# A change to a kernel

A Trainium2 kernel in raw Bass. Each change is traced through the code before it is run; then its result is given, and at the end why.

## The inputs

From the reference program:

~~~python
D_MODEL = 1024
BATCH = 1
SEQ = 512
DEPTH = 1
DEC_BATCH = 8
DEC_SEQ = 8
PAST_LEN = 4096
PAGE_SIZE = 128
D_MIX = D_MODEL
D_A = D_MIX // 2
D_B = D_MIX - D_A
DH_A = 128
H_A = D_A // DH_A
DH_B = 64
H_B = D_B // DH_B
CONV_W = 4
CHUNK = 64
R_DECAY = 64
R_AAA = 64
R_GATE = 128
D_A_IN = 4 * D_A + 2 * H_A
D_B_IN = 3 * D_B + R_DECAY + R_AAA + R_GATE
D_IN = D_A_IN + D_B_IN
N_EXPERTS = 16
N_GROUPS = 4
EXPERTS_PER_GROUP = N_EXPERTS // N_GROUPS
TOP_K = 2
D_EXP = 512
ALPHA = (2 * DEPTH) ** 0.25
BETA = (8 * DEPTH) ** -0.25
LN_EPS = 1e-5
GN_EPS_A = 1e-6
GN_EPS_B = 64e-5
kernel_name = 'hybrid_mlstm_rwkv7_moe_step'
_drawn_inputs = setup_inputs
def setup_inputs(seed: int = 0) -> dict:
    key = jax.random.key(seed)
    ks = iter(jax.random.split(key, 48))
    f32 = jnp.float32
    nrm = lambda shape, s=1.0: jax.random.normal(next(ks), shape, f32) * s
    return {
        'x_prompt': nrm((BATCH, SEQ, D_MODEL)),
        'x_sample': nrm((DEC_BATCH, DEC_SEQ, D_MODEL)),
        'state_mlstm_C': nrm((DEPTH, DEC_BATCH, H_A, DH_A, DH_A), 0.1),
        'state_mlstm_n': nrm((DEPTH, DEC_BATCH, H_A, DH_A), 0.1),
        'state_mlstm_m': nrm((DEPTH, DEC_BATCH, H_A)),
        'state_mlstm_conv': nrm((DEPTH, DEC_BATCH, CONV_W - 1, 2 * D_A)),
        'state_rwkv_S': nrm((DEPTH, DEC_BATCH, H_B, DH_B, DH_B), 0.1),
        'state_rwkv_shift': nrm((DEPTH, DEC_BATCH, D_B_IN)),
        'ln0_g': 1.0 + nrm((D_MODEL,), 0.02),
        'ln0_b': nrm((D_MODEL,), 0.02),
        'w_in': nrm((DEPTH, D_MODEL, D_IN), D_MODEL ** -0.5),
        'conv_w': nrm((DEPTH, CONV_W, 2 * D_A), CONV_W ** -0.5),
        'conv_b': nrm((DEPTH, 2 * D_A), 0.02),
        'b_i': nrm((DEPTH, H_A), 0.1),
        'b_f': 3.0 + nrm((DEPTH, H_A), 0.5),
        'gn_a_g': 1.0 + nrm((DEPTH, D_A), 0.02),
        'mu_shift': jax.random.uniform(next(ks), (DEPTH, D_B_IN), f32),
        'w0': jax.random.uniform(next(ks), (DEPTH, D_B), f32, minval=-4.0, maxval=0.0),
        'w2': nrm((DEPTH, R_DECAY, D_B), 0.5 * R_DECAY ** -0.5),
        'a0': nrm((DEPTH, D_B), 0.1),
        'a2': nrm((DEPTH, R_AAA, D_B), 0.5 * R_AAA ** -0.5),
        'g2': nrm((DEPTH, R_GATE, D_B), R_GATE ** -0.5),
        'k_k': 1.0 + nrm((DEPTH, D_B), 0.1),
        'k_a': 1.0 + nrm((DEPTH, D_B), 0.1),
        'r_k': nrm((DEPTH, H_B, DH_B), 0.1),
        'lnx_g': 1.0 + nrm((DEPTH, D_B), 0.02),
        'lnx_b': nrm((DEPTH, D_B), 0.02),
        'w_out': nrm((DEPTH, D_MIX, D_MODEL), BETA * D_MIX ** -0.5),
        'ln1_g': 1.0 + nrm((DEPTH, D_MODEL), 0.02),
        'ln1_b': nrm((DEPTH, D_MODEL), 0.02),
        'w_router': nrm((D_MODEL, N_EXPERTS), D_MODEL ** -0.5),
        'b_router': nrm((N_EXPERTS,), 0.01),
        'we_gate': nrm((DEPTH, N_EXPERTS, D_MODEL, D_EXP), D_MODEL ** -0.5),
        'we_up': nrm((DEPTH, N_EXPERTS, D_MODEL, D_EXP), D_MODEL ** -0.5),
        'we_down': nrm((DEPTH, N_EXPERTS, D_EXP, D_MODEL), BETA * D_EXP ** -0.5),
        'ln2_g': 1.0 + nrm((DEPTH, D_MODEL), 0.02),
        'ln2_b': nrm((DEPTH, D_MODEL), 0.02),
    }
def setup_inputs(seed=0):
    import zlib
    import numpy as np
    out = dict(_drawn_inputs(seed))
    spreads = {}
    factors = {'gn_a_g': 5.922, 'lnx_g': 8.0, 'lnx_b': 16.962, 'ln2_g': 8.645, 'ln2_b': 7.896}
    for name, (base, spread) in spreads.items():
        noise = np.random.default_rng([zlib.crc32(name.encode()), seed]).standard_normal(out[name].shape)
        drawn = base * np.exp(spread * noise) if base else spread * noise
        out[name] = jnp.asarray(drawn.astype(out[name].dtype))
    for name, factor in factors.items():
        out[name] = (out[name] * factor).astype(out[name].dtype)
    return out
~~~

## The kernel

This version passes the check below. Parts that the changes do not touch are left out, as marked.

~~~python
from contextlib import ExitStack
import math
import numpy as np
import concourse.bass as bass
import concourse.mybir as mybir
from concourse.alu_op_type import AluOpType as ALU
F32 = mybir.dt.float32
BF16 = mybir.dt.bfloat16
U32 = mybir.dt.uint32
ACT = mybir.ActivationFunctionType
AX = mybir.AxisListType
D, SEQ, NB, LS = 1024, 512, 8, 8
NS = NB * LS
N = SEQ + NS
TILES = SEQ // 128 + 1
PT = TILES - 1
KD = D // 128
DA, DB = 512, 512
HA, DHA = 4, 128
HB, DHB = 8, 64
NJ = DB // 128
DA_IN = 4 * DA + 2 * HA
NE, EG, NG, DE = 16, 4, 4, 512
# ... lines 24 to 27 left out
CAP = 128
SCRATCH = {"x_kept": (N, D), "x1_rows": (N, D), "y_slots": (NE * CAP, D)}
def rows(i):
    return 128 if i < PT else NS
def cols(i):
    return slice(128 * i, 128 * i + rows(i))
def build(nc, dr, stage=9):
    with ExitStack() as ctx:
# ... lines 36 to 38 left out
        bank = [ctx.enter_context(nc.psum_tensor(f"bank{i}", [128, 512], F32)) for i in range(8)]
        ends = {}
        class Region:
            def __init__(self, at, size):
                self.at, self.end = at, at + size
            def __call__(self, *dims):
                n = int(np.prod(dims))
                ap = arena[:, self.at:self.at + n]
                self.at += n
                assert self.at <= self.end, (self.at, self.end)
                if len(dims) == 2:
                    ap = ap.rearrange("p (a b) -> p a b", a=dims[0])
                if len(dims) == 3:
                    ap = ap.rearrange("p (a b c) -> p a b c", a=dims[0], b=dims[1])
                return ap
        KEEP, T1, T2 = 26800, 13300, 10800
        keep = Region(0, KEEP)
# ... lines 56 to 65 left out
        seqmask = keep(NB)
# ... lines 67 to 74 left out
        arr = keep(NJ, 2, N)
# ... lines 76 to 112 left out
        g = Region(t1_after_raw + N + DB + 585 + 14 * 128, T1)
        LI, LF, bb, mm, d0, d1, wsr, emt, ta_, tb_ = (g(N) for _ in range(10))
        m0r, mprev, blast, mlast, wold = g(8), g(12), g(12), g(12), g(12)
        gbias, gtok, gw = keep(8), keep(TILES, 8), g(8, 8)
        assert g.at <= KEEP + T1
        b = Region(t1_after_raw, T1 - 1208)
        zc, th = b(604), b(604)
        qT, kT = [b(N) for _ in range(2)], [b(N) for _ in range(2)]
        qt = b(N)
# ... lines 122 to 128 left out
        c = Region(KEEP, T1)
        xwm = c.at
        X = [c(4, 128) for _ in range(2)]
        W = [c(4, 128) for _ in range(2)]
        MT = [c(4, 128) for _ in range(2)]
        kppad = [Region(xwm + 1024 * w, 1024)(2, NB, 64) for w in range(2)]
        zt = Region(xwm + 2048, 512)(NJ, 2, NS)
        kpt = [c(2, DB) for _ in range(2)]
# ... lines 137 to 141 left out
        ssum, sqs = c(HB), c(HB)
        t2 = Region(KEEP + T1, T2)
        xT = t2(KD, N)
        NW = 5
        wring = t2(NW, KD, 128)
        vext = arena[:, 53200 - TILES * HA * 129:].rearrange("p (i h c) -> p i h c", i=TILES, h=HA)
        assert t2.at <= 53200 - TILES * HA * 129
        c = Region(KEEP + T1, T2)
        G = [c(2, HB, 256) for _ in range(2)]
        Y = [c(HB, 128) for _ in range(2)]
        SsT = Region(arr_off(G[1]), 4096)(NJ, NB, 128)
        o = Region(KEEP, T1)
        xln = o(TILES, D)
# ... lines 155 to 161 stand in the diff
        gmax, gsum, gtop = e(TILES, NG), e(TILES, NG), e(TILES, NG)
        t80a, t80b, brr = e(TILES, NE), e(TILES, NE), e(NE)
        one5, slotA, slotB, gA, gB = (e(TILES) for _ in range(5))
# ... lines 165 to 174 stand in the diff
        xs = [e(D) for _ in range(2)]
        xsT = [e(KD, CAP) for _ in range(2)]
        NF = DE // 128
        hsl, hid = e(2, CAP), e(NF, CAP)
        wexp = []
        for at in (KEEP + T1, arr_off(arr)):
# ... lines 181 to 187 stand in the diff
        e = Region(arr_off(hg), TILES * D)
        dhid = e(NF, N)
        dw = wexp[1]
        class Sems(dict):
            def __missing__(self, name):
                self[name] = ctx.enter_context(nc.semaphore(name))
                return self[name]
        q_ = Sems()
# ... lines 196 to 203 stand in the diff
            return 2 + 5 * j + what
        def wcol(n):
            j, what = divmod(n - 2, 5)
# ... lines 207 to 221 left out
        def LV(i):
            return 7 if i < PT else 3
        def ix(i, l, q):
# ... lines 225 to 230 stand in the diff
            return ("Z", "U", "O", "G")[l - (1 if i < PT else 0)] if i and 0 <= l - (1 if i < PT else 0) < 4 else None
        MU, CWR, CBR, KKR, KAR, W0R, A0R, RKR = 0, 14, 46, 54, 58, 62, 66, 70
        HW0, HA0, OMKA = 0, 4, 8
# ... lines 234 to 238 left out
        def sa(ap):
            return ap[:, SEQ:N].rearrange("p (b t) -> p b t", b=NB)
        def wide(ap, n):
            return ap.unsqueeze(2).to_broadcast([ap.shape[0], ap.shape[1], n])
        @block.sync
        def _(sp):
            for k, (name, at) in enumerate((("mu_shift", MU), ("conv_w", CWR), ("conv_b", CBR), ("k_k", KKR),
# ... lines 246 to 248 left out
                sp.dma_start(prow[at:at + n, :], flat(src, n)).then_inc(q_["prm_loaded"], 16)
            for i in range(TILES):
                src = dr["x_prompt"][0, 128 * i:128 * i + 128, :] if i < PT else dr["x_sample"].rearrange("b t d -> (b t) d")
                sp.dma_start(x[0:rows(i), i, :], src).then_inc(x_loaded[i], 16)
                if i == 0:
                    for ap, name in ((ln_g, "ln0_g"), (ln_b, "ln0_b")):
                        sp.dma_start(ap, brow(dr[name], D)).then_inc(q_["ln0_loaded"], 16)
# ... lines 256 to 296 left out
            for h in range(HB):
# ... lines 298 to 301 left out
            sp.dma_start(wout, dr["w_out"][0].rearrange("(k p) c -> p k c", p=128)).then_inc(q_["wout_loaded"], 16)
            sp.wait_ge(q_["ps_ready"], 1)
            store(dr["p_S"][0, 0].rearrange("(j h) v k -> (h v) j k", h=2), pS)
            for h in range(HB):
                sp.wait_ge(q_["ss_read"], h + 1)
# ... lines 307 to 310 left out
            for i in range(TILES):
                sp.dma_start(xln[0:rows(i), i, :], dr["x_kept"][128 * i:128 * i + rows(i), :]).then_inc(q_["x_back"], 16)
            for ap, src, w in ((l1g, dr["ln1_g"][0], D), (l1b, dr["ln1_b"][0], D), (l2g, dr["ln2_g"][0], D), (l2b, dr["ln2_b"][0], D), (brr, dr["b_router"], NE)):
                sp.dma_start(ap, brow(src, w)).then_inc(q_["x_back"], 16)
            sp.dma_start(wrt, dr["w_router"].rearrange("(k p) c -> p k c", p=128)).then_inc(q_["x_back"], 16)
            for i in range(TILES):
                sp.wait_ge(q_["ln1_done"], i + 1)
                sp.dma_start(dr["x1_rows"][128 * i:128 * i + rows(i), :], xln[0:rows(i), i, :]).then_inc(q_["x1_stored"], 16)
            sp.wait_ge(q_["mix_projected"], TILES)
            def expert_w(e_, p_):
                wg, wu, wd = wexp[p_]
                for w, name in ((wg, "we_gate"), (wu, "we_up")):
                    sp.dma_start(w, dr[name][0, bass.ds(e_, 1)].rearrange("a (k p) c -> p (a k) c", p=128)).then_inc(wgu_loaded[p_], 16)
                return lambda: sp.dma_start(wd, dr["we_down"][0, bass.ds(e_, 1)].rearrange("a (k p) c -> p (a k) c", p=128)).then_inc(wd_loaded[p_], 16)
            expert_w(0, 0)()
            expert_w(1, 1)()
            with sp.Fori(0, NE // 2 - 1) as it:
                for p_ in range(2):
                    sp.wait_ge(q_["hidden"], 4 * it + 2 * p_ + 2)
# ... lines 330 to 338 stand in the diff
                with sp.Fori(0, NE) as it:
                    sp.wait_ge(q_["all_down"], TILES * it)
                    for w, name in zip(dw, ("we_gate", "we_up", "we_down")):
                        sp.dma_start(w, dr[name][0, bass.ds(it, 1)].rearrange("a (k p) c -> p (a k) c", p=128)).then_inc(q_["all_w"], 16)
            for i in range(TILES):
                sp.wait_ge(q_["y_ready"], i + 1)
                dst = dr["y_prompt"][0, 128 * i:128 * i + 128, :] if i < PT else dr["y_sample"].rearrange("b t d -> (b t) d")
                store(dst, xln[0:rows(i), i, :])
# ... lines 347 to 349 left out
        def _(pool):
            step = [0]
            def link(ins):
                step[0] += 1
                ins.then_inc(q_["pool_step"], 1)
                pool.wait_ge(q_["pool_step"], step[0])
# ... lines 356 to 365 left out
            link(pool.memset(resets[:, SEQ:N:LS], 0.0))
# ... lines 367 to 375 left out
            link(pool.memset(seqmask, 1.0))
            keep_where(seqmask, [[-LS, NB]], 0, 1)
            keep_where(seqmask, [[LS, NB]], LS - 1, -1)
# ... lines 379 to 447 left out
            for i in range(TILES):
# ... lines 449 to 451 left out
                for w, src in enumerate((nbeta, kap)):
                    if i < PT:
                        ins = pool.tensor_tensor(ktmp[:, w, :, :], src[:, :, cols(i)], wide(ec[:, :, i], 128), ALU.mult)
# ... lines 455 to 458 left out
                for l in range(LV(i)):
                    for q in range(2):
# ... lines 461 to 467 left out
                        pool.tensor_tensor(MT[q][0:n, :, 0:n], G[i % 2][0:n, 0, 4 * q:4 * q + 4, 0:n],
                                           lvl[0:n, l, 0:n].unsqueeze(1).to_broadcast([n, 4, n]), ALU.mult).then_inc(q_["mt_ready"], 1)
# ... lines 470 to 475 left out
            for h in range(HB):
                if h == 0:
# ... lines 478 to 487 stand in the diff
                if e_ >= 2:
                    pool.wait_ge(q_["xs_turned"], e_ - 1)
                else:
                    pool.wait_ge(q_["routed"], 1)
                pool.indirect_dma_start(out=xs[e_ % 2], out_offset=None, in_=dr["x1_rows"], in_offset=bass.IndirectOffsetOnAxis(ap=idxu[:, e_ % NE:e_ % NE + 1], axis=0)).then_inc(xs_loaded[e_ % 2], 16)
            pool.wait_ge(q_["y_stored"], 16 * NE)
# ... lines 494 to 503 stand in the diff
            def link(ins):
                step[0] += 1
                ins.then_inc(q_["act_step"], 1)
                act.wait_ge(q_["act_step"], step[0])
            act.wait_ge(q_["x_moments"], 1)
            act.activation(rstd, mv[:, :, 1], ACT.Sqrt).then_inc(q_["x_std"], 1)
            for i in range(TILES):
                act.wait_ge(q_["x_turned"], i + 1)
                for q in range(2):
                    v = bank[2 * (i % 2) + q].rearrange("p (a b) -> p a b", a=4)[:, :, 0:rows(i)]
                    ins = act.copy(xT[:, 4 * q:4 * q + 4, cols(i)], v)
                ins.then_inc(q_["xt_ready"], 1)
            def to_raw(n):
# ... lines 517 to 525 left out
                if n < 22:
                    sv = rw[:, 513:585].rearrange("p (b t) -> p b t", b=NB)
                    act.copy(sv[:, :, 0], shiftc[:, shift_tile(n), :])
                    act.copy(rw[:, 1:513], A[:, :])
                    act.copy(sv[:, :, 1:9], B[:, 0:NS].rearrange("p (b t) -> p b t", b=NB)).then_inc(q_["slot_read"], 1)
                else:
                    sv = rw[:, 515:603].rearrange("p (b t) -> p b t", b=NB)
                    c = 4 * ((n - 22) % 2) + (n - 22) // 2
                    if k < 16:
                        act.copy(rw[:, 0:3], resets[:, 0:SEQ:128][:, 0:3])
                    act.copy(sv[:, :, 0:3], convc[:, c, :].rearrange("p (b w) -> p b w", b=NB))
                    act.copy(rw[:, 3:515], A[:, :])
                    act.copy(sv[:, :, 3:11], B[:, 0:NS].rearrange("p (b t) -> p b t", b=NB)).then_inc(q_["slot_read"], 1)
# ... lines 539 to 553 left out
            act.copy(woldb, bank[5][:, 64:112].rearrange("p (h c) -> p h c", h=HA)).then_inc(q_["gate_exps"], 1)
# ... lines 555 to 563 left out
            def post(j):
# ... lines 565 to 568 left out
                act.copy(vtok[0:NS, PT, 128 * j:128 * j + 128], bank[7][0:NS, 128:256]).then_inc(q_["post_read"], 1)
            def to_heads(j, what):
# ... lines 571 to 573 left out
                if what == MV:
                    act.copy(vext[:, 0:PT, j, 0:128], A)
                    act.copy(vext[0:NS, PT, j, 0:128], B).then_inc(q_["slot_read"], 1)
# ... lines 577 to 581 left out
            for j in range(NJ):
# ... lines 583 to 599 left out
                act.activation(nrm[:, SEQ:N], bank[5][:, 0:NS], ACT.Sqrt).then_inc(q_["norms"], 1)
# ... lines 601 to 606 left out
            def unit(h):
# ... lines 608 to 637 left out
                act.copy(hh[0:NS, PT, :], bank[5][0:NS, 129:258]).then_inc(q_["num_read"], 1)
# ... lines 639 to 650 left out
            def recur(i, what):
# ... lines 652 to 654 left out
                if what == "Z":
                    act.wait_ge(q_["z_projected"], i + 1)
                    act.copy(Zs[0:n], bank[6][0:n, :]).then_inc(q_["z_read"], 1)
                if what == "O":
                    act.wait_ge(q_["o_projected"], i + 1)
                    act.copy(hg[0:n, i, DA:D], bank[6 if i < PT else 4][0:n, :]).then_inc(q_["o_read"], 1)
# ... lines 661 to 663 left out
            for i in range(TILES):
# ... lines 665 to 668 left out
                for w in range(2):
                    ins = act.copy(kpt[i % 2][0:n, w, :], bank[2 + w][0:n, :])
                ins.then_inc(q_["kt_read"], 1)
                for l in range(LV(i)):
                    for q in range(2):
                        if l:
                            hi, lo = block_of(n, l)
                            act.wait_ge(q_["w_projected"], ix(i, l, q) + 1)
                            act.copy(W[q][hi, :, lo], bank[q][hi, :].rearrange("p (h t) -> p h t", h=4)[:, :, lo]).then_inc(q_["w_read"], 1)
                    recur(i - 1, hooks(i, l))
            recur(PT - 1, "G")
            for j in range(NJ):
                act.wait_ge(q_["st_turned"], j + 1)
                act.wait_ge(q_["sst_zero"], 1)
                act.copy(SsT[0:64, j, :, 0:64], bank[2 * (j % 2)][0:64, :].rearrange("p (b v) -> p b v", b=NB))
                act.copy(SsT[64:128, j, :, 64:128], bank[2 * (j % 2) + 1][64:128, :].rearrange("p (b v) -> p b v", b=NB)).then_inc(q_["st_read"], 1)
            act.wait_ge(q_["zt_projected"], 1)
            act.copy(zt, bank[6].rearrange("p (j v t) -> p j v t", j=NJ, v=2)).then_inc(q_["zt_ready"], 1)
# ... lines 687 to 705 stand in the diff
                act.wait_ge(q_["x1_in_psum"], i + 1)
                for q in range(2):
                    v = bank[4 + 2 * (i % 2) + q].rearrange("p (a b) -> p a b", a=4)[:, :, 0:n]
                    ins = act.copy(x1T[:, 4 * q:4 * q + 4, cols(i)], v)
# ... lines 710 to 712 left out
            def xs_copy(e_, p_):
                act.wait_ge(q_["xs_turned"], e_ + 1)
                for q in range(2):
                    ins = act.copy(xsT[p_][:, 4 * q:4 * q + 4, :], bank[6 + q].rearrange("p (k c) -> p k c", k=4))
                ins.then_inc(q_["xst_ready"], 1)
            xs_copy(0, 0)
            with act.Fori(0, NE // 2) as it:
                for p_ in range(2):
# ... lines 721 to 725 left out
                    act.wait_ge(q_["down"], 2 * it + p_ + 1)
                    act.wait_ge(q_["y_stored"], 32 * it + 16 * p_)
                    act.copy(ysb[0][:, 0:512], bank[4][:, :])
# ... lines 729 to 737 stand in the diff
                    for q in range(2):
                        v = bank[6 + q].rearrange("p (a b) -> p a b", a=4)[:, :, 0:n]
                        ins = act.copy(dxT[:, 4 * q:4 * q + 4, cols(i)], v)
                    ins.then_inc(q_["all_xt"], 1)
                with act.Fori(0, NE) as it:
                    for f in range(NF):
# ... lines 744 to 746 left out
                        act.activation(dhs[:, SEQ:N], bank[1][:, 0:NS], ACT.Silu).then_inc(q_["all_silu"], 1)
# ... lines 748 to 750 left out
        def _(dve):
            step = [0]
            def link(ins):
                step[0] += 1
                ins.then_inc(q_["dve_step"], 1)
                dve.wait_ge(q_["dve_step"], step[0])
# ... lines 757 to 797 left out
            def gate_rows():
# ... lines 799 to 808 left out
                dve.tensor_copy(LF[R, SEQ:N], bank[5][R, NS:2 * NS]).then_inc(q_["gate_steps"], 1)
# ... lines 810 to 988 left out
            def recur(i, what):
# ... lines 990 to 1004 left out
                if what == "G":
                    dve.wait_ge(q_["o_read"], i + 1)
# ... lines 1007 to 1024 left out
            for i in range(TILES):
# ... lines 1026 to 1029 left out
                for s_ in range(4):
                    q, w = s_ // 2, s_ % 2
                    dve.wait_ge(q_["grams"], 4 * i + s_ + 1)
                    for odd in range(2):
                        src = bank[2 * (s_ % 3) + odd][0:n, :].rearrange("p (h v t) -> p h v t", h=2, v=2)[:, :, :, 0:n]
                        dst = G[i % 2][0:n, w, 4 * q + odd:4 * q + 4:2, :].rearrange("p h (v t) -> p h v t", v=2)[:, :, :, 0:n]
                        ins = dve.tensor_tensor(dst, src, tri[0:n].unsqueeze(1).to_broadcast([n, 2, 2, n]), ALU.mult)
                    ins.then_inc(q_["gram_read"], 1)
                for l in range(LV(i)):
                    for q in range(2):
                        k = ix(i, l, q)
                        Yq = Y[i % 2][0:n, 4 * q:4 * q + 4, 0:n]
                        if l == 0:
                            idn = ident[0:n, 0:n].unsqueeze(1).to_broadcast([n, 4, n])
# ... lines 1044 to 1060 left out
            for h2 in range(2):
                r = slice(64 * h2, 64 * h2 + 64)
                ins = dve.tensor_copy(pS[r], bank[5][r, 0:256].rearrange("p (j k) -> p j k", j=NJ))
# ... lines 1064 to 1073 stand in the diff
                    ins = dve.bn_stats(out=st2[0:n, q, :], in_=y[:, 512 * q:512 * q + 512])
                link(ins)
                link(dve.bn_aggr(out=mv[0:n, 0, :], in_=st2[0:n]))
                dve.tensor_scalar(mv[0:n, 0, 1:2], mv[0:n, 0, 1:2], 1e-5, None, ALU.add).then_inc(q_["ln_moments"], 1)
                dve.wait_ge(q_["ln_std"], stat)
                link(dve.reciprocal(rstd[0:n, 0:1], rstd[0:n, 0:1]))
                link(dve.tensor_scalar(y, y, mv[0:n, 0, 0:1], rstd[0:n, 0:1], ALU.subtract, ALU.mult))
            dve.wait_ge(q_["x_back"], 16 * (TILES + 6))
            for i in range(TILES):
                n = rows(i)
                y = xln[0:n, i, :]
# ... lines 1085 to 1091 left out
                norm_rows(y, n, i + 1)
                link(dve.tensor_tensor(y, y, l1g[0:n], ALU.mult))
                dve.tensor_tensor(y, y, l1b[0:n], ALU.add).then_inc(q_["ln1_done"], 1)
# ... lines 1095 to 1097 left out
            lv = bank[4][:, 0:TILES * NE].rearrange("p (i e) -> p i e", i=TILES)
# ... lines 1099 to 1101 left out
            dve.tensor_tensor(probs, probs, wide(one5, NE), ALU.subtract).then_inc(q_["routing"], 1)
# ... lines 1103 to 1105 left out
            link(dve.tensor_tensor(probs, probs, wide(one5, NE), ALU.mult))
            link(dve.tensor_tensor(sl, probs, brr.unsqueeze(1).to_broadcast([128, TILES, NE]), ALU.add))
# ... lines 1108 to 1111 left out
            def first_of(dst, src, top, scratch):
                link(dve.tensor_tensor(grp(dst), grp(src), wide(f1(top), EG), ALU.is_ge))
                for k in range(1, EG):
                    link(dve.tensor_reduce(f1(scratch), grp(dst)[:, :, 0:k], AX.X, ALU.max))
                    link(dve.scalar_tensor_tensor(out=grp(dst)[:, :, k], in0=f1(scratch), scalar=0.0, in1=grp(dst)[:, :, k], op0=ALU.is_equal, op1=ALU.mult))
            link(dve.tensor_reduce(f1(gmax), grp(sl), AX.X, ALU.max))
            first_of(t80a, sl, gmax, gsum)
            link(dve.scalar_tensor_tensor(out=t80b, in0=t80a, scalar=NEG, in1=sl, op0=ALU.mult, op1=ALU.add))
            link(dve.tensor_reduce(f1(gsum), grp(t80b), AX.X, ALU.max))
            link(dve.tensor_tensor(gmax, gmax, gsum, ALU.add))
            link(dve.tensor_copy(f1(gtop), f1(gsum)))
            first_of(gate, t80b, gtop, gsum)
# ... lines 1124 to 1126 left out
            for k in range(1, NG):
                link(dve.tensor_reduce(one5, gtop[:, :, 0:k], AX.X, ALU.max))
                link(dve.scalar_tensor_tensor(out=gtop[:, :, k], in0=one5, scalar=0.0, in1=gtop[:, :, k], op0=ALU.is_equal, op1=ALU.mult))
# ... lines 1130 to 1136 left out
            link(dve.tensor_tensor(gate, gate, wide(one5, NE), ALU.mult))
            dve.wait_ge(q_["routed"], 2)
            rk = bank[5][:, 0:TILES * NE].rearrange("p (i e) -> p i e", i=TILES)
            link(dve.tensor_reduce(flagf, bank[5][:, TILES * NE:TILES * NE + NE], AX.X, ALU.max))
            dve.tensor_scalar(flagu, flagf, CAP + 0.5, None, ALU.is_gt)
            link(dve.scalar_tensor_tensor(out=inb, in0=rk, scalar=CAP - 0.5, in1=s01, op0=ALU.is_lt, op1=ALU.mult))
# ... lines 1143 to 1153 stand in the diff
            dve.tensor_tensor(idxu, idxf, iv[:, :, 0], ALU.add).then_inc(q_["routing"], 1)
            link(dve.tensor_reduce(slotA, sl, AX.X, ALU.max))
            link(dve.tensor_reduce(slotB, sl, AX.X, ALU.add))
            link(dve.tensor_tensor(slotB, slotB, slotA, ALU.subtract))
            link(dve.tensor_tensor(t80a, sl, wide(slotA, NE), ALU.is_equal))
            link(dve.tensor_tensor(t80a, t80a, inb, ALU.mult))
            link(dve.tensor_tensor(t80b, inb, t80a, ALU.subtract))
            link(dve.tensor_tensor(t80a, t80a, gate, ALU.mult))
            link(dve.tensor_tensor(t80b, t80b, gate, ALU.mult))
            link(dve.tensor_reduce(gA, t80a, AX.X, ALU.add))
            link(dve.tensor_reduce(gB, t80b, AX.X, ALU.add))
            dve.tensor_scalar(slotAu, slotA, -1.0, 0.0, ALU.add, ALU.max)
            dve.tensor_scalar(slotBu, slotB, -1.0, 0.0, ALU.add, ALU.max).then_inc(q_["slots_ready"], 1)
# ... lines 1167 to 1170 left out
            for i in range(TILES):
                n = rows(i)
                ins = dve.tensor_scalar(xln[0:n, i, :], xln[0:n, i, :], ALPHA, None, ALU.mult)
            link(ins)
            with dve.Fori(0, NE // 2) as it:
                for p_ in range(2):
                    for hf in range(2):
# ... lines 1178 to 1192 stand in the diff
                    dve.wait_ge(q_["all_gate"], it + 1)
                    for f in range(NF):
                        dve.wait_ge(q_["all_silu"], NF * it + f + 1)
                        dve.tensor_tensor(dhid[:, f, 0:SEQ], dhs[:, 0:SEQ], bank[2][:, :], ALU.mult)
                        dve.tensor_tensor(dhid[:, f, SEQ:N], dhs[:, SEQ:N], bank[3][:, 0:NS], ALU.mult).then_inc(q_["all_hid"], 1)
                    for i in range(TILES):
                        n = rows(i)
                        dve.wait_ge(q_["all_down"], TILES * it + i + 1)
                        for q in range(2):
                            yq = xln[0:n, i, 512 * q:512 * q + 512]
# ... lines 1203 to 1214 stand in the diff
            pe.wait_ge(q_["prm_loaded"], 128)
            pe.wait_ge(q_["hist_loaded"], 48)
# ... lines 1217 to 1222 left out
            for i in range(TILES):
# ... lines 1224 to 1227 left out
                for k in range(KD):
# ... lines 1229 to 1232 left out
            for i in range(TILES):
                for k in range(KD):
                    ins = pe.matmul(bank[7][0:rows(i), 8 * i:8 * i + 8], xT[:, k, cols(i)], gw[:, k, :], start=k == 0, stop=k == KD - 1)
            ins.then_inc(q_["gates_on_pe"], 1)
            def slot(n):
# ... lines 1238 to 1242 left out
                if 2 <= n < 22 and (n - 2) % 5 in (MV, MO):
                    for i in range(TILES):
                        dst = A[:, 128 * i:128 * i + 128] if i < PT else B[0:NS, 0:128]
                        for k in range(KD):
                            ins = pe.matmul(dst, xT[:, k, cols(i)], w[:, k, :], start=k == 0, stop=k == KD - 1)
                else:
                    for k in range(KD):
                        pe.matmul(A[:, :], w[:, k, :], xT[:, k, 0:SEQ], start=k == 0, stop=k == KD - 1)
                        ins = pe.matmul(B[:, 0:NS], w[:, k, :], xT[:, k, SEQ:N], start=k == 0, stop=k == KD - 1)
                ins.then_inc(q_["slot_projected"], 1)
            def both(A, B, lhs, rhs):
                pe.matmul(A, lhs, rhs[:, 0:SEQ], start=True, stop=True)
                return pe.matmul(B, lhs, rhs[:, SEQ:N], start=True, stop=True)
# ... lines 1256 to 1372 left out
            def recur(i, what):
# ... lines 1374 to 1379 left out
                if what == "Z" and i < PT:
                    if i:
                        pe.wait_ge(q_["state"], i)
                        pe.wait_ge(q_["o_read"], i)
# ... lines 1384 to 1425 left out
                if what == "G":
                    if i < PT:
                        pe.wait_ge(q_["state"], i + 1)
                    pe.matmul(bank[7][0:n, :], sgl[:, cols(i)], g2w, start=True, stop=True).then_inc(q_["g_projected"], 1)
            for i in range(TILES):
# ... lines 1431 to 1438 left out
                for s_ in range(4):
                    q, w = s_ // 2, s_ % 2
                    if s_ == 1:
                        pe.wait_ge(q_["kt_read"], i + 1)
# ... lines 1443 to 1475 left out
            pe.wait_ge(q_["sst_loaded"], 16 * HB)
# ... lines 1477 to 1485 left out
            for h in range(HB):
# ... lines 1487 to 1490 left out
            pe.wait_ge(q_["o_read"], PT)
# ... lines 1492 to 1494 left out
            pe.wait_ge(q_["sst_scaled"], 1)
            for h in range(HB):
# ... lines 1497 to 1502 stand in the diff
                for b in range(NB):
                    pe.matmul(dst[r, 64 * b:64 * b + 64], SsT[:, j, b, r], ident[:, r], start=b == 0, stop=False, skip_group_check=True)
                pe.matmul(dst[r, :], vtok[0:NS, PT, H], kppad[h % 2][0:NS, 1], start=False, stop=False, skip_group_check=True)
# ... lines 1506 to 1531 stand in the diff
                if i >= 2:
                    pe.wait_ge(q_["x1_turned"], i - 1)
                else:
                    pe.wait_ge(q_["ht_ready"], TILES)
                for k in range(KD):
                    ins = pe.transpose(bank[4 + 2 * (i % 2) + k // 4][:, 128 * (k % 4):128 * (k % 4) + n], xln[0:n, i, 128 * k:128 * k + 128], ident[0:n, 0:n])
                ins.then_inc(q_["x1_in_psum"], 1)
            pe.wait_ge(q_["x1_turned"], TILES)
            for i in range(TILES):
                for k in range(KD):
                    ins = pe.matmul(bank[4][0:rows(i), NE * i:NE * i + NE], x1T[:, k, cols(i)], wrt[:, k, :], start=k == 0, stop=k == KD - 1)
            ins.then_inc(q_["routed"], 1)
            pe.wait_ge(q_["routing"], 2)
            for i in range(TILES):
                for i2 in range(i + 1):
                    pe.matmul(bank[5][:, NE * i:NE * i + NE], ones if i2 < i else tri_p[:, 0, :], s01[:, i2, :], start=i2 == 0, stop=i2 == i)
            for i in range(TILES):
                ins = pe.matmul(bank[5][:, NE * TILES:NE * TILES + NE], ones, s01[:, i, :], start=i == 0, stop=i == PT)
            ins.then_inc(q_["routed"], 1)
# ... lines 1551 to 1557 stand in the diff
                pe.wait_ge(xs_loaded[p_], 8 * (e_ - p_) + 16)
                for k in range(KD):
                    ins = pe.transpose(bank[6 + k // 4][:, 128 * (k % 4):128 * (k % 4) + CAP], xs[p_][:, 128 * k:128 * k + 128], ident)
                ins.then_inc(q_["xs_turned"], 1)
            turn(0, 0)
            with pe.Fori(0, NE // 2) as it:
                for p_ in range(2):
# ... lines 1565 to 1567 left out
                    for hf in range(2):
                        dst = bank[2 * p_ + hf]
                        for g_, w in enumerate((wg, wu)):
                            for f2 in range(2):
                                f = 2 * hf + f2
                                for k in range(KD):
                                    ins = pe.matmul(dst[:, 256 * g_ + 128 * f2:256 * g_ + 128 * f2 + CAP], w[:, k, 128 * f:128 * f + 128], xsT[p_][:, k, :], start=k == 0, stop=k == KD - 1)
# ... lines 1575 to 1581 left out
                    for f in range(NF):
                        if f % 2 == 0:
                            pe.wait_ge(q_["hid_ready"], 4 * it + 2 * p_ + f // 2 + 1)
                        for q in range(2):
                            ins = pe.matmul(bank[4 + q][0:CAP, :], hid[:, f, :], wd[:, f, 512 * q:512 * q + 512], start=f == 0, stop=f == NF - 1)
                    ins.then_inc(q_["down"], 1)
            over = pe.value_load(flagu[0:1, 0:1], min_val=0, max_val=1)
            with pe.If(over):
                for i in range(TILES):
# ... lines 1591 to 1594 left out
                    for k in range(KD):
# ... lines 1596 to 1624 left out
def arr_off(ap):
    return ap.offset
# ... lines 1627 to 1639 left out
    arrays, dr = {}, {}
    for name in INS:
        arrays[name] = np.ascontiguousarray(inputs[name])
        dr[name] = nc.dram_tensor(name, arrays[name].shape, F32, kind="ExternalInput").ap()
    for name, shape in OUTS:
        dr[name] = nc.dram_tensor(name, shape, F32, kind="ExternalOutput").ap()
    for name, shape in SCRATCH.items():
        dr[name] = nc.dram_tensor(name, shape, F32, kind="Internal").ap()
# ... lines 1648 to 1650 left out
~~~

## The check

Each version is built for the chip and then run in the instruction-level simulator with its race detector on. The run must end, and the outputs must be finite and agree with the reference within bounds. A version can fail by a data race, a semaphore race, a deadlock, NaN or inf, wrong values, a read of memory that it has not written, or a refusal by the build. The simulator fills memory that was never written with NaN and refuses most reads of bytes that still belong to an earlier tile.

## Change 1, to the kernel above

~~~diff
--- before.py
+++ after.py
@@ -155,7 +155,7 @@
         l1g, l1b, l2g, l2b = o(D), o(D), o(D), o(D)
         wrt = o(KD, NE)
         wout = arena[:, arr_off(arr):arr_off(arr) + KD * D].rearrange("p (a b) -> p a b", a=KD)
-        hT = Region(arr_off(arr) + KD * D, KD * N)(KD, N)
+        hT = [Region(at, 4 * N)(4, N) for at in (KEEP + T1, 53200 - 4 * N)]
         x1T = Region(arr_off(hg), TILES * D)(KD, N)
         e = Region(o.at, KEEP + T1 - o.at)
         probs, sl, gate, s01, inb = (e(TILES, NE) for _ in range(5))
@@ -165,10 +165,11 @@
         slotAu, slotBu = (e(TILES).bitcast(U32) for _ in range(2))
         idxf, idxu, flagf, flagu = e(NE), e(NE).bitcast(U32), e(1), e(1).bitcast(U32)
         slot0 = keep(NE)
-        places = keep(CAP)
+        places = keep(CAP // 2).bitcast(BF16)
         ones = keep(128)
         tokid = keep(TILES).bitcast(BF16).rearrange("p (i c) -> p i c", c=2)
-        onehot = [e(NE * CAP // 2).bitcast(BF16).rearrange("p (e c) -> p e c", e=NE) for _ in range(1)]
+        ranks = e(TILES * NE // 2).bitcast(BF16).rearrange("p (i e) -> p i e", i=TILES)
+        onehot = [w(NE * CAP // 2).bitcast(BF16).rearrange("p (e c) -> p e c", e=NE) for w in (e, Region(arr_off(l1g), D), Region(arr_off(l1b), D))]
         e = Region(arr_off(l1g), 2 * D)
         ysb = [e(D) for _ in range(2)]
         e = Region(arr_off(hg), TILES * D)
@@ -181,7 +182,7 @@
             w = Region(at, 12288)
             wexp.append((w(KD, DE), w(KD, DE), w(NF, D)))
         e = Region(arr_off(arr), 12288)
-        ya = [(e(D), e(D)) for _ in range(2)]
+        ya = [(e(D), e(D)) for _ in range(TILES)]
         e = Region(KEEP + T1, 12288)
         dx, dxT = e(TILES, D), e(KD, N)
         dhs, dgc = e(N), e(TILES)
@@ -196,8 +197,8 @@
         x_loaded = [q_[f"x_loaded{i}"] for i in range(TILES)]
         w_loaded = [q_[f"w_loaded{i}"] for i in range(NW)]
         wgu_loaded, wd_loaded = w_loaded[0:2], w_loaded[2:4]
-        xs_loaded = [q_[f"rows_gathered{i}"] for i in range(2)]
-        ya_loaded = xs_loaded
+        ya_loaded = [q_[f"rows_gathered{i}"] for i in range(TILES)]
+        xs_loaded = ya_loaded[0:2]
         block = ctx.enter_context(nc.Block())
         R_, K_, MV, V_, MO = range(5)
         def slot_of(j, what):
@@ -225,6 +226,9 @@
             return 14 * i + 2 * l + q
         def ix2(i, l, q):
             return 12 * i + 2 * (l - 1) + q
+        def spread(eng, h, w):
+            return eng.tensor_tensor(kppad[h % 2][0:NS, w], kpt[PT % 2][0:NS, w, 64 * h:64 * h + 64].unsqueeze(1).to_broadcast([NS, NB, 64]),
+                                     seqmask[0:NS].unsqueeze(2).to_broadcast([NS, NB, 64]), ALU.mult)
         def block_of(n, l):
             return (slice(64, 128), slice(0, 64)) if l == 6 else (slice(0, n), slice(0, n))
         def hooks(i, l):
@@ -330,9 +334,10 @@
                     down = expert_w(2 * it + 2 + p_, p_)
                     sp.wait_ge(q_["down"], 2 * it + p_ + 1)
                     down()
-            sp.wait_ge(q_["combined"], TILES)
+            sp.wait_ge(q_["slots_ready"], 1)
             over = sp.value_load(flagu[0:1, 0:1], min_val=0, max_val=1)
             with sp.If(over):
+                sp.wait_ge(q_["combined"], TILES)
                 sp.wait_ge(q_["down"], NE)
                 for i in range(TILES):
                     sp.dma_start(dx[0:rows(i), i, :], dr["x1_rows"][128 * i:128 * i + rows(i), :]).then_inc(q_["all_x"], 16)
@@ -478,10 +483,7 @@
                     pool.wait_ge(q_["kt_read"], TILES)
                 if h >= 2:
                     pool.wait_ge(q_["ss_projected"], h - 1)
-                for w in range(2):
-                    ins = pool.tensor_tensor(kppad[h % 2][0:NS, w], kpt[PT % 2][0:NS, w, 64 * h:64 * h + 64].unsqueeze(1).to_broadcast([NS, NB, 64]),
-                                             seqmask[0:NS].unsqueeze(2).to_broadcast([NS, NB, 64]), ALU.mult)
-                ins.then_inc(q_["kp_spread"], 1)
+                spread(pool, h, 1).then_inc(q_["kp_spread"], 1)
             pool.wait_ge(q_["routing"], 3)
             pool.wait_ge(q_["x1_stored"], 16 * TILES)
             for e_ in range(NE + 1):
@@ -494,10 +496,8 @@
             pool.wait_ge(q_["slots_ready"], 1)
             for i in range(TILES):
                 n = rows(i)
-                if i >= 2:
-                    pool.wait_ge(q_["combined"], i - 1)
-                for dst, ix_ in zip(ya[i % 2], (slotAu, slotBu)):
-                    pool.indirect_dma_start(out=dst[0:n], out_offset=None, in_=dr["y_slots"], in_offset=bass.IndirectOffsetOnAxis(ap=ix_[0:n, i:i + 1], axis=0)).then_inc(ya_loaded[i % 2], 16)
+                for dst, ix_ in zip(ya[i], (slotAu, slotBu)):
+                    pool.indirect_dma_start(out=dst[0:n], out_offset=None, in_=dr["y_slots"], in_offset=bass.IndirectOffsetOnAxis(ap=ix_[0:n, i:i + 1], axis=0)).then_inc(ya_loaded[i], 16)
         @block.scalar
         def _(act):
             step = [0]
@@ -687,19 +687,23 @@
             recur(PT, "Z")
             recur(PT, "O")
             recur(PT, "G")
-            for i in range(TILES):
+            def h_copy(i):
                 n = rows(i)
                 act.wait_ge(q_["h_turned"], i + 1)
                 if i == 0:
                     act.wait_ge(q_["ss_projected"], HB)
                 for q in range(2):
                     v = bank[4 + 2 * (i % 2) + q].rearrange("p (a b) -> p a b", a=4)[:, :, 0:n]
-                    ins = act.copy(hT[:, 4 * q:4 * q + 4, cols(i)], v)
+                    ins = act.copy(hT[q][:, :, cols(i)], v)
                 ins.then_inc(q_["ht_ready"], 1)
             def row_std(stat, n):
                 act.wait_ge(q_["ln_moments"], stat)
                 act.activation(rstd[0:n, 0:1], mv[0:n, 0, 1:2], ACT.Sqrt).then_inc(q_["ln_std"], 1)
-            for i in range(TILES):
+            h_copy(0)
+            h_copy(1)
+            for i in range(TILES):
+                if i + 2 < TILES:
+                    h_copy(i + 2)
                 row_std(i + 1, rows(i))
             for i in range(TILES):
                 n = rows(i)
@@ -729,9 +733,10 @@
                     act.copy(ysb[0][:, 512:1024], bank[5][:, :]).then_inc(q_["y_slots_ready"], 1)
                     act.wait_ge(q_["y_slots_ready"], 2 * it + p_ + 1)
                     act.dma_start(dr["y_slots"].rearrange("(e c) d -> e c d", c=CAP)[bass.ds(2 * it + p_, 1)].rearrange("a c d -> (a c) d"), ysb[0]).then_inc(q_["y_stored"], 16)
-            act.wait_ge(q_["combined"], TILES)
+            act.wait_ge(q_["slots_ready"], 1)
             over = act.value_load(flagu[0:1, 0:1], min_val=0, max_val=1)
             with act.If(over):
+                act.wait_ge(q_["combined"], TILES)
                 for i in range(TILES):
                     n = rows(i)
                     act.wait_ge(q_["all_turned"], i + 1)
@@ -1064,10 +1069,15 @@
             ins.then_inc(q_["ps_ready"], 1)
             recur(PT, "U")
             dve.tensor_tensor(SsT[:, :, :, :], SsT[:, :, :, :], ec[:, :, 4:12].unsqueeze(3).to_broadcast([128, NJ, NB, 128]), ALU.mult).then_inc(q_["sst_scaled"], 1)
+            dve.wait_ge(q_["kt_read"], TILES)
+            for h in range(2):
+                spread(dve, h, 0).then_inc(q_["kb_spread"], 1)
             for h in range(HB):
                 r = slice(64 * (h % 2), 64 * (h % 2) + 64)
                 dve.wait_ge(q_["ss_projected"], h + 1)
                 dve.tensor_copy(Sld[r, h // 2, :, :], bank[h % 4][r, :].rearrange("p (b k) -> p b k", b=NB)).then_inc(q_["ss_read"], 1)
+                if h < HB - 2:
+                    spread(dve, h + 2, 0).then_inc(q_["kb_spread"], 1)
             recur(PT, "G")
             def norm_rows(y, n, stat):
                 for q in range(2):
@@ -1143,11 +1153,11 @@
             link(dve.tensor_tensor(t80a, rk, slot0.unsqueeze(1).to_broadcast([128, TILES, NE]), ALU.add))
             link(dve.tensor_tensor(sl, t80a, inb, ALU.mult))
             link(dve.scalar_tensor_tensor(out=t80b, in0=rk, scalar=1.0, in1=inb, op0=ALU.add, op1=ALU.mult))
-            link(dve.tensor_scalar(t80b, t80b, -1.0, None, ALU.add))
-            for i in range(TILES):
-                if i:
-                    dve.wait_ge(q_["onehot_used"], i)
-                dve.tensor_tensor(onehot[0], places.unsqueeze(1).to_broadcast([128, NE, CAP]), t80b[:, i, :].unsqueeze(2).to_broadcast([128, NE, CAP]), ALU.is_equal).then_inc(q_["onehot"], 1)
+            link(dve.tensor_scalar(ranks, t80b, -1.0, None, ALU.add))
+            for i in range(TILES):
+                if i >= 3:
+                    dve.wait_ge(q_["onehot_used"], i - 2)
+                dve.tensor_tensor(onehot[i % 3], places.unsqueeze(1).to_broadcast([128, NE, CAP]), ranks[:, i, :].unsqueeze(2).to_broadcast([128, NE, CAP]), ALU.is_equal).then_inc(q_["onehot"], 1)
             dve.wait_ge(q_["onehot_used"], TILES)
             iv = bank[6][:, 0:2 * NE].rearrange("p (e c) -> p e c", c=2)
             link(dve.tensor_scalar(idxf, iv[:, :, 1], 128.0, None, ALU.mult))
@@ -1178,15 +1188,24 @@
                         dve.wait_ge(q_["hid_silu"], 4 * it + 2 * p_ + hf + 1)
                         dve.wait_ge(q_["down"], 2 * it + p_)
                         dve.tensor_tensor(hid[:, 2 * hf:2 * hf + 2, :], hsl, bank[2 * p_ + hf][:, 256:512].rearrange("p (f c) -> p f c", f=2), ALU.mult).then_inc(q_["hid_ready"], 1)
-            for i in range(TILES):
-                n = rows(i)
-                dve.wait_ge(ya_loaded[i % 2], 16 * (NE // 2 + 1 - i % 2) + 32 * (i // 2 + 1))
+            def combine(i):
+                n = rows(i)
+                dve.wait_ge(ya_loaded[i], 32 + (16 * (NE // 2 + 1 - i) if i < 2 else 0))
                 y = xln[0:n, i, :]
-                link(dve.scalar_tensor_tensor(out=y, in0=ya[i % 2][0][0:n], scalar=gA[0:n, i:i + 1], in1=y, op0=ALU.mult, op1=ALU.add))
-                dve.scalar_tensor_tensor(out=y, in0=ya[i % 2][1][0:n], scalar=gB[0:n, i:i + 1], in1=y, op0=ALU.mult, op1=ALU.add).then_inc(q_["combined"], 1)
-            dve.wait_ge(q_["combined"], TILES)
+                link(dve.scalar_tensor_tensor(out=y, in0=ya[i][0][0:n], scalar=gA[0:n, i:i + 1], in1=y, op0=ALU.mult, op1=ALU.add))
+                dve.scalar_tensor_tensor(out=y, in0=ya[i][1][0:n], scalar=gB[0:n, i:i + 1], in1=y, op0=ALU.mult, op1=ALU.add).then_inc(q_["combined"], 1)
+                dve.wait_ge(q_["combined"], i + 1)
+            def last_norm(i):
+                n = rows(i)
+                y = xln[0:n, i, :]
+                norm_rows(y, n, TILES + i + 1)
+                link(dve.tensor_tensor(y, y, l2g[0:n], ALU.mult))
+                dve.tensor_tensor(y, y, l2b[0:n], ALU.add).then_inc(q_["y_ready"], 1)
             over = dve.value_load(flagu[0:1, 0:1], min_val=0, max_val=1)
+            steps_before = step[0]
             with dve.If(over):
+                for i in range(TILES):
+                    combine(i)
                 with dve.Fori(0, NE) as it:
                     dve.wait_ge(q_["all_read"], TILES * it)
                     dve.tensor_copy(dgc.unsqueeze(2), s01[:, :, bass.ds(it, 1)]).then_inc(q_["all_gate"], 1)
@@ -1203,12 +1222,13 @@
                             ins = dve.scalar_tensor_tensor(out=yq, in0=bank[4 + q][0:n, :], scalar=dgc[0:n, i:i + 1], in1=yq, op0=ALU.mult, op1=ALU.add)
                         ins.then_inc(q_["all_read"], 1)
                 dve.wait_ge(q_["all_read"], TILES * NE)
-            for i in range(TILES):
-                n = rows(i)
-                y = xln[0:n, i, :]
-                norm_rows(y, n, TILES + i + 1)
-                link(dve.tensor_tensor(y, y, l2g[0:n], ALU.mult))
-                dve.tensor_tensor(y, y, l2b[0:n], ALU.add).then_inc(q_["y_ready"], 1)
+                for i in range(TILES):
+                    last_norm(i)
+            step[0] = steps_before
+            with dve.Else():
+                for i in range(TILES):
+                    combine(i)
+                    last_norm(i)
         @block.tensor
         def _(pe):
             pe.wait_ge(q_["ident_ready"], 1)
@@ -1497,6 +1517,7 @@
                 r = slice(64 * (h % 2), 64 * (h % 2) + 64)
                 j, H = h // 2, slice(64 * h, 64 * h + 64)
                 pe.wait_ge(q_["kp_spread"], h + 1)
+                pe.wait_ge(q_["kb_spread"], h + 1)
                 if h >= 4:
                     pe.wait_ge(q_["ss_read"], h - 3)
                 dst = bank[h % 4]
@@ -1506,26 +1527,37 @@
                 ins = pe.matmul(dst[r, :], Us[0:NS, H], kppad[h % 2][0:NS, 0], start=False, stop=True, skip_group_check=True)
                 ins.then_inc(q_["ss_projected"], 1)
             recur(PT, "G")
-            for i in range(TILES):
+            def turn_h(i):
                 n = rows(i)
                 if i == 0:
+                    pe.wait_ge(q_["o_read"], TILES)
+                    pe.wait_ge(q_["ps_ready"], 1)
+                if i == 1:
                     pe.wait_ge(q_["hb_done"], TILES)
-                    pe.wait_ge(q_["o_read"], TILES)
                 if i >= 2:
                     pe.wait_ge(q_["ht_ready"], i - 1)
                 for k in range(KD):
                     ins = pe.transpose(bank[4 + 2 * (i % 2) + k // 4][:, 128 * (k % 4):128 * (k % 4) + n], hg[0:n, i, 128 * k:128 * k + 128], ident[0:n, 0:n])
                 ins.then_inc(q_["h_turned"], 1)
-            pe.wait_ge(q_["wout_loaded"], 16)
-            for i in range(TILES):
+            def mix(i):
                 n = rows(i)
                 pe.wait_ge(q_["ht_ready"], i + 1)
                 if i >= 2:
                     pe.wait_ge(q_["mix_read"], i - 1)
+                else:
+                    pe.wait_ge(q_["ss_read"], HB)
                 for q in range(2):
                     for k in range(KD):
-                        ins = pe.matmul(bank[2 * (i % 2) + q][0:n, :], hT[:, k, cols(i)], wout[:, k, 512 * q:512 * q + 512], start=k == 0, stop=k == KD - 1)
+                        ins = pe.matmul(bank[2 * (i % 2) + q][0:n, :], hT[k // 4][:, k % 4, cols(i)], wout[:, k, 512 * q:512 * q + 512], start=k == 0, stop=k == KD - 1)
                 ins.then_inc(q_["mix_projected"], 1)
+            turn_h(0)
+            pe.wait_ge(q_["wout_loaded"], 16)
+            mix(0)
+            turn_h(1)
+            for i in range(1, TILES):
+                if i + 1 < TILES:
+                    turn_h(i + 1)
+                mix(i)
             for i in range(TILES):
                 n = rows(i)
                 pe.wait_ge(q_["ln1_done"], i + 1)
@@ -1551,7 +1583,7 @@
             for i in range(TILES):
                 pe.wait_ge(q_["onehot"], i + 1)
                 for e_ in range(NE):
-                    ins = pe.matmul(bank[6][0:CAP, 2 * e_:2 * e_ + 2], onehot[0][:, e_, :], tokid[:, i, :], start=i + e_ == 0, stop=i == PT, skip_group_check=True)
+                    ins = pe.matmul(bank[6][0:CAP, 2 * e_:2 * e_ + 2], onehot[i % 3][:, e_, :], tokid[:, i, :], start=i + e_ == 0, stop=i == PT, skip_group_check=True)
                 ins.then_inc(q_["onehot_used"], 1)
             pe.wait_ge(q_["routing"], 3)
             def turn(e_, p_):
~~~

### Trace

1. The diff, hunk by hunk.
- `hT`: two halves of 4*576 = 2304 words, at 40100 and 50896.
- `places` bf16, new `ranks` bf16, three `onehot` buffers (`e`, `l1g`, `l1b`).
- `ya`: five pairs; `ya_loaded`: five semaphores; `xs_loaded` is the first two.
- `spread` helper; Pool keeps w=1, DVE takes w=0 with `kb_spread`.
- SP and ACT: `slots_ready` before `value_load`, `combined` moved into the If.
- Pool gathers lose the `combined` wait.
- ACT: `h_copy` runs two tiles ahead of `row_std`.
- DVE: onehot ring of three; combine and last norm in If and Else, with the step counter restored.
- PE: `kb_spread` wait; `turn_h` and `mix` interleaved; onehot index `i % 3`.

2. hT bytes. KEEP+T1 = 26800+13300 = 40100. hT[0] is 40100..42404, inside G[0] (40100..44196). hT[1] is 50896..53200, inside `vext` (50620..53200); Y ends at 50340. Can a G[0] reader still be live? Tile PT=4 uses G[0]. `h_copy(0)` waits `h_turned` 1, and PE issues that only after waiting `o_read` TILES and after its own recurrence work. It also waits `ss_projected` HB. SsT is G[1], 44196..48292, outside hT[0]. The `vext` readers belong to the earlier `unit` phase. Afterwards `wexp[0]` (40100..52388) is loaded behind `sp.wait_ge(q_["mix_projected"], TILES)`. No overlap in time is printed.

3. `turn_h(0)` no longer waits `hb_done` TILES. Is hg row tile 0 complete? hooks(1, l) runs `recur(0, "G")` inside the i=1 trip, and DVE increments `ps_ready` after its tile loop. PE waits `ps_ready` and `o_read` TILES, and both sit behind tile 0's G on DVE and ACT. The skill's PSUM page says the VectorE and ScalarE queues are strict FIFO, so these signals from later instructions cover it. Banks 4 and 5: bank 4's last reader is the ACT O copy for PT, covered by `o_read`; bank 5's is the pS copy, covered by `ps_ready`. Banks 6 and 7 are first written by `turn_h(1)`, after `hb_done` TILES, hence after the gate product of PT in bank 7 is used. The body of the DVE G step is left out.

4. mix banks. `mix(0)` uses banks 0,1 and `mix(1)` banks 2,3; the state copies read banks h%4 until `ss_read` 8. Both trips wait `ss_read` HB. For i>=2, `mix_read` i-1 frees the pair. hT index: k//4 selects the half and k%4 the row, matching `hT[q]` written from k = 4q..4q+3.

5. Does the interleave deadlock? PE: turn 0, mix 0 (`ht_ready` 1), turn 1, turn 2 (`ht_ready` 1), mix 1 (`ht_ready` 2), turn 3 (`ht_ready` 2), mix 2 (`ht_ready` 3, `mix_read` 1), turn 4 (`ht_ready` 3), mix 3 (`ht_ready` 4, `mix_read` 2), mix 4. ACT: copy 0, copy 1, copy 2, std 1, copy 3, std 2, copy 4, std 3, std 4, std 5. Copy 3 needs turn 3, which needs only mix 1 before it. Copy 4 needs mix 2, hence `mix_read` 1, given by DVE on tile 0. mix 3 needs `mix_read` 2, which needs DVE past tile 0's norm, hence std 1, already issued. Besides std 1, tile 0's DVE work needs only mix 0 and `x_back`. The chain advances. `hb_done` TILES in turn 1 depends on ACT's `recur(PT, "G")`, issued before `h_copy(0)`.

6. DVE spread. kppad[0] w=0 lies on X[0] and kppad[1] w=0 on W[0]. Can PE still be reading X[0] or W[0]? DVE issues the spreads after `recur(PT, "U")` and after the SsT scaling. U is the step that consumes the finished inverse; its DVE body is left out, but a copy of U out of PSUM needs PE's product first. W feeds the X projections that DVE has already absorbed. kpt[0] is guarded by `dve.wait_ge(q_["kt_read"], TILES)`. seqmask was made by linked Pool instructions before the per-tile `mt_ready` signals.
Reuse: spread(h+2) follows `ss_projected` h+1, so PE is done with kppad[h%2]. At h=0 it writes head 2; at h=5, head 7; eight `kb_spread` increments in all. PE head 7 waits 8. Pool writes w=1 in disjoint words. Both SBUF inputs start at partition 0, so the different-quadrant hazard on the skill's VectorE page does not arise. xln reloads over kpt and kppad: their last readers finish before `ss_read` 8, which SP waits for in its h loop.

7. onehot. Each buffer is 16*128/2 = 1024 words, exactly D, so it fits `l1g` and `l1b`. Their last readers are DVE's own LN1 multiplies and adds, followed by `link` waits and `routed` waits. `ysb` takes the same words only after the experts start, behind `routing` 3, which follows `onehot_used` TILES. Trips: i=0,1,2 do not wait; i=3 waits used>=1 and writes buffer 0; i=4 waits >=2 and writes buffer 1. PE reads `onehot[i % 3]` after `onehot` i+1. l2g and l2b lie beyond both.

8. bf16 values. `ranks` holds -1..127 and `places` presumably 0..127, all exact in bf16. No accumulation is involved. The instruction that fills `places` is left out; the name and logical shape [128, 128] are unchanged. The `e` region has 40100-36144 = 3956 words; `ranks` adds 40, and the two additional onehots live elsewhere. `t80b` is still read as fp32 only before being overwritten.

9. ya. Ten buffers take 10240 of 12288 words at `arr`, which is wexp[1]. Pool starts the gathers after `y_stored` 16*NE, so expert 15's down product has finished. The dense path loads `dw` into the same words, but SP waits `combined` TILES inside the If first.
Counts: 17 xs gathers put 9 on semaphore 0 and 8 on semaphore 1. Waits: i=0: 32+144 = 176; i=1: 32+128 = 160; i>=2: 32. Each is the full sum of all increments, so partial counts from two in-flight gathers cannot satisfy it. PE's wait for the seventeenth gather is 8*16+16 = 144. Can ya increments fill that? The turn call in the loop is among omitted lines; the shared use of semaphores 0 and 1 and the Pool gate `y_stored` are kept, so the diff adds no new mix there.

10. Flag reads. `flagu` is written on DVE ahead of many linked steps and ahead of `slots_ready`. SP and ACT wait `slots_ready` 1, which has one increment. DVE reads it after its own completed step waits. Nothing printed rewrites it.

11. If/Else on DVE. The If branch combines five tiles, runs the dense loop, then norms. The Else alternates `combine(i)` and `last_norm(i)`. Is the step count right in the Else? `step[0] = steps_before` restores the value in force at runtime when the If was skipped, so each `link` wait matches. No DVE instruction follows. `combine(i)` ends with a wait for `combined` i+1 before `bn_stats` reads y; in the If, `all_read` covers it. Statistic numbers 6..10 keep their order for ACT. The assignment between If and Else emits no instruction. Whether the raw builder offers `dve.Else()` cannot be read from the printed lines.

12. Weighing. No data race, count error or cycle was found. The riskiest new access is DVE's write of kppad w=0 over X[0] and W[0]; it closes through `recur(PT, "U")` and the `ss_projected` wait. Next is the early `turn_h(0)`, closed by `ps_ready` and `o_read` TILES. Residual doubt lies in omitted lines (the filler of `places`, the U body) and in the Else form. The forecast is that the version passes.

Verdict before the run: it passes the check (chance of passing: 83 in 100).

### Result

The version passed the check.

## Why change 1 passed

A near version deadlocked:

~~~text
DeadlockException: Deadlock detected!
simulate(): machine quiescent with 64 timeline(s) still parked — deadlock:
  core 0 I-1380: parked on SemWait { wait: SyncWait { sync_type: semaphore, id: 212, ant_name: Some("h_turned"), wait_mode: sem_ge_imm, wait_value: Some(5), wait_reg: None }, receive_overhead_ns: 8 }
  core 0 I-199: parked on SemWait { wait: SyncWait { sync_type: semaphore, id: 136, ant_name: Some("ln1_done"), wait_mode: sem_ge_imm, wait_value: Some(1), wait_reg: None }, receive_overhead_ns: 0 }
[cut]
~~~

From that version to this one:

~~~diff
--- before.py
+++ after.py
@@ -688,5 +688,5 @@
             recur(PT, "O")
             recur(PT, "G")
-            for i in range(TILES):
+            def h_copy(i):
                 n = rows(i)
                 act.wait_ge(q_["h_turned"], i + 1)
@@ -700,5 +700,9 @@
                 act.wait_ge(q_["ln_moments"], stat)
                 act.activation(rstd[0:n, 0:1], mv[0:n, 0, 1:2], ACT.Sqrt).then_inc(q_["ln_std"], 1)
-            for i in range(TILES):
+            h_copy(0)
+            h_copy(1)
+            for i in range(TILES):
+                if i + 2 < TILES:
+                    h_copy(i + 2)
                 row_std(i + 1, rows(i))
             for i in range(TILES):
@@ -1550,6 +1554,8 @@
             pe.wait_ge(q_["wout_loaded"], 16)
             mix(0)
+            turn_h(1)
             for i in range(1, TILES):
-                turn_h(i)
+                if i + 1 < TILES:
+                    turn_h(i + 1)
                 mix(i)
             for i in range(TILES):
~~~

The change could most easily break where ACT's copies of the turned rows meet its square roots. In the passing version ACT runs copies 0, 1, 2, root 1, copy 3, root 2, copy 4, root 3. PE issues `turn_h(4)` after `mix(2)` and before `mix(3)`. `mix(3)` waits `pe.wait_ge(q_["mix_read"], i - 1)`, that is 2. DVE reaches its second tile only after tile 0's `dve.wait_ge(q_["ln_std"], stat)`, and root 1 is already issued by then.

The near version held a ring. ACT ran all five copies before any `row_std`, so it parked on `h_turned` 5, as the message's I-1380 shows. PE's `turn_h(4)` stood behind `mix(3)`, which wanted `mix_read` 2. DVE sat in tile 0's norm wanting `ln_std` 1, which ACT gives only after copy 4. The park on `ln1_done` 1 is a consequence: tile 0's norm never ends. The PE and DVE parks are likely, since the message shown is cut.

By the printed order either edit, the ACT interleave or the earlier `turn_h`, would break the ring; neither alone was run. The rule comes from the code: each queue's waits run in program order. Where DVE signals `mix_read` is left out; the reading puts it before that tile's norm.

On a chip. No chip run of this version is shown, and a pass in the simulator leaves that open.

The trace in hindsight. Step 5 decided it: "mix 3 needs `mix_read` 2, which needs DVE past tile 0's norm, hence std 1, already issued." That is the ring the near version closed, with PE's and ACT's orders listed correctly. Recounted: 2580 words of `vext`, hT[1] from 50896, 3956 words in `e`, waits 176, 160 and 32, and 144 for the seventeenth gather all hold.

Step 6 rested on the left-out U body, step 8 on the unseen filler of `places`, step 9 on the omitted turn call, and step 5 on the unprinted place of `mix_read`. The pass settles, for the simulator, the doubts over `dve.Else()`, `places` and the early `kppad` write. Step 12 named that write as riskiest; the near run shows the queue order mattered at least as much.

To carry over. When a two-slot PE, ACT and DVE pipeline is interleaved, write out each engine's wait order and check that no engine must finish all its copies before giving a signal that an earlier slot's release depends on, when one of those copies waits for work that stands behind the wait for that release.
